# A change to a kernel

A Trainium2 kernel in raw Bass. Each change is traced through the code before it is run; then its result is given, and at the end why.

## The inputs

From the reference program:

~~~python
D_MODEL = 1024
BATCH = 1
SEQ = 512
DEPTH = 2
N_MIXERS = 2
N_HGRN_LAYERS = (DEPTH + 1) // 2
N_ATTN_LAYERS = DEPTH // 2
HGRN_EXPAND = 128
HGRN_HEADS = D_MODEL // HGRN_EXPAND
HGRN_KEY_DIM = HGRN_EXPAND
HGRN_VAL_DIM = D_MODEL // HGRN_HEADS
HGRN_QK_WIDTH = HGRN_HEADS * HGRN_KEY_DIM
HGRN_V_WIDTH = HGRN_HEADS * HGRN_VAL_DIM
HGRN_IN_WIDTH = 2 * HGRN_QK_WIDTH + 2 * HGRN_V_WIDTH
HGRN_CHUNK = 64
ATTN_HEAD_DIM = 128
DILATED_GROUPS = ((128, 1), (512, 4), (2048, 16))
HEADS_PER_GROUP = 4
N_GROUPS = len(DILATED_GROUPS)
ATTN_HEADS = HEADS_PER_GROUP * N_GROUPS
ATTN_WIDTH = ATTN_HEADS * ATTN_HEAD_DIM
ROPE_THETA = 10000.0
D_FF = ((8 * D_MODEL // 3 + 255) // 256) * 256
NORM_EPS = 1e-6
DEPTH_2 = 1
D_RNN = D_MODEL
RG_HEADS = 4
RG_BLOCK = D_RNN // RG_HEADS
RG_C = 8.0
CONV4_WIDTH = 4
D_CONV = D_MODEL
CONV3_WIDTH = 3
D_FF_2 = ((8 * D_MODEL + 3 * 256 - 1) // (3 * 256)) * 256
PLE_DIM = 256
EPS = 1e-6
W_IN = sum(IN_SPLITS)
_drawn_inputs = setup_inputs
def setup_inputs(seed=0):
    out = dict(first_inputs(seed))
    for name, value in second_inputs(seed + 1).items():
        if name != "x":
            out[name + "_2"] = value
    return out
def setup_inputs(seed=0):
    import zlib
    import numpy as np
    out = dict(_drawn_inputs(seed))
    spreads = {}
    factors = {'hgrn_out_norm': 3.08,
     'b_rg_r_2': 61.482,
     'b_rg_i_2': 32.893,
     'g_ple_2': 7.301,
     'norm_ffn': 3.586,
     'attn_w_qkv': 3.229,
     'attn_w_out': 3.226}
    for name, (base, spread) in spreads.items():
        noise = np.random.default_rng([zlib.crc32(name.encode()), seed]).standard_normal(out[name].shape)
        drawn = base * np.exp(spread * noise) if base else spread * noise
        out[name] = __import__('jax').numpy.asarray(drawn.astype(out[name].dtype))
    for name, factor in factors.items():
        out[name] = (out[name] * factor).astype(out[name].dtype)
    return out
~~~

## The kernel

This version passes the check below. Parts that the changes do not touch are left out, as marked.

~~~python
from contextlib import ExitStack
import itertools
import numpy as np
import concourse.bass as bass
from concourse import mybir
F32 = mybir.dt.float32
F32R = mybir.dt.float32r
U8 = mybir.dt.uint8
ALU = mybir.AluOpType
ACT = mybir.ActivationFunctionType
AX_X = mybir.AxisListType.X
P = 128
S = 512
# ... lines 14 to 17 left out
TT = S // P
HG = 8
AH = 12
GH = 4
# ... lines 22 to 25 left out
CUT = 32
# ... lines 27 to 41 left out
def panel_plan():
    at, first = 0, {}
    for name, n in (("f", 4), ("q", 4), ("i", 4), ("g", 4), ("hgrn_out", 4),
# ... lines 45 to 49 left out
        first[name] = at
        at += n
    first["end"] = at
    return first
def group_plan():
    at, first = 0, {}
    for name, n in (("f", 4), ("q", 4), ("i", 4), ("g", 4), ("hgrn_out", 4),
# ... lines 57 to 61 left out
        first[name] = at
        at += n
# ... lines 64 to 92 left out
class Chain:
    def __init__(self, eng, sem):
        self.eng, self.sem, self.base, self.k, self.i, self.per = eng, sem, 0, 0, None, 0
    def now(self):
        return self.base + self.k if self.i is None else self.per * self.i + (self.base + self.k)
    def step(self, ins):
        ins.then_inc(self.sem, 1)
        self.k += 1
    def settle(self):
        self.eng.wait_ge(self.sem, self.now())
    def link(self, ins):
        self.step(ins)
# ... lines 105 to 107 left out
        self.k, self.i, self.per = 0, i, per
# ... lines 109 to 115 left out
def build(nc, wall, x_t, p_t, vecs_d, ident_d, cs_d, lmask_d, amask_d, sel_d, out_t):
    with ExitStack() as ctx:
# ... lines 118 to 146 left out
        mst = sb("mst", [P, AH, TT])
        lst = sb("lst", [P, AH, TT])
# ... lines 149 to 177 left out
        aqk = place("aqk", "a", 0, [P, 2 * AH, S])
        av = place("av", "a", 24, [P, 3, TT, S])
        o_raw = place("o_raw", "a", 0, [P, AH, S])
        ao_hi = place("ao_hi", "a", 12, [P, AH, S], F32R)
        ao_lo = place("ao_lo", "a", 24, [P, AH, S], F32R)
        cs = place("cs", "a", 36, [P, 2, S])
        rot = place("rot", "a", 38, [P, 2, S])
        s_ab = [place("s_a", "a", 40, [P, TT, P]), place("s_b", "a", 41, [P, TT, P])]
        av_moved = [place(f"av_moved{n}", *(("un", n - 2) if n // 2 else ("a", 42 + n)), [P, S]) for n in range(TT)]
# ... lines 187 to 209 left out
        PB = [ctx.enter_context(nc.psum_tensor(f"bank{i}", [P, S], F32)) for i in range(8)]
# ... lines 211 to 293 left out
        blocks_turned = sem("blocks_turned")
        v2_taken = sem("v2_taken")
        v_moved = sem("v_moved")
# ... lines 297 to 342 left out
            eng.wait_ge(s, value)
            eng.sem_inc(waits_apart, 1)
        def vec(first, j):
            return vecs[:, first + j:first + j + 1]
        def vec_i(first, i, step, s):
            return vecs[:, bass.ds(i * step + (first + s), 1)]
        def span_of(l):
            return 1 << (l - 1)
        def decay_at(p, l):
            m = span_of(l)
            if m == 1:
                return forget[:]
            at = 2 * S - 4 * S // m
            return decay[p % 2][:, at:at + 2 * S // m]
        def halves_of(t, l):
            m = span_of(l)
            b = t.rearrange("p (n c) -> p n c", c=2 * m)
            return b[:, :, 0:m], b[:, :, m:2 * m]
        def later_half(t, l):
            m = span_of(l)
            return t.rearrange("p (a n c) -> p a n c", a=2 * TT, c=2 * m)[:, :, :, m:2 * m]
        def level_mask(l):
            m = span_of(l)
            t = lmask[:, LEVELS.index(m), :].rearrange("p (a n c) -> p a n c", a=1, c=2 * m)[:, :, :, m:2 * m]
            return t.to_broadcast([P, 2 * TT, P // (2 * m), m])
        def level_bank(l):
            return PB[5 + l % 2]
        def ends_of(p, l):
            t = decay_at(p, l).rearrange("p (n two) -> p n two", two=2)
            to = [P, S // span_of(l), span_of(l)]
            return t[:, :, 0:1].to_broadcast(to), t[:, :, 1:2].to_broadcast(to)
        def late_head(p, l):
            if l == 4 and p:
                return 2 * p - 2
            if l == 0 and p > 1:
                return 2 * p - 3
        def tail_bank(hd):
            return PB[5] if hd == HG - 1 else PB[7]
        def root_bank(hd):
            return PB[6] if hd == HG - 1 else MS
        def key_bank(hd):
            return PB[hd - 1] if hd >= HG - 2 else tail_bank(hd)
        def root_of(hd):
            return rstd if hd == HG - 1 else rstd2
        def keys_turned(hd):
            t = decay[0][:, 0:3 * P].rearrange("p (c d) -> p c d", d=P)
            return t if hd == HG - 1 else k_endt
        def states_of(hd):
            t = decay[0][:, S:S + 3 * P].rearrange("p (c d) -> p c d", d=P)
            return t if hd == HG - 1 else state
        def score_bank(hd):
            return PB[5] if hd < GH else PB[5 + hd % 2]
        def turn_bank(hd):
            return PB[7] if hd < GH or hd % 2 == 0 else MS
        def weigh_bank(hd):
            return PB[7] if hd < GH else PB[(4, 5, 6, 7, 2, 3, 2, 3)[hd - GH]]
        def factor_bank(hd):
# ... lines 400 to 405 stand in the diff
            t = PB[5 + g][0:GH, :]
            return by_residue(t, g) if g else in_order(t)
        def in_order(t, g=1):
            if g == 2:
                return t.rearrange("p (a b r) -> p a b r", b=TT, r=TT)
            return t.rearrange("p (a r) -> p a r", r=TT)
        def lrow(g):
            return ssq[0:GH, :] if g == 2 else sq[0:GH, g, :]
        def by_four(t):
            return t.rearrange("p (a r) -> p r a", r=TT)
        def by_residue(t, g=1):
            if g == 2:
# ... lines 418 to 424 stand in the diff
            return (PB[6], PB[7]) if (g, t) == (0, 2) else (PB[0], PB[1]) if (g, t) == (0, 3) else pair(GRP[f"a{g}"] + t)
        def rg_banks(q):
            return [PB[n] for n in ((4, 5), (6, 7), (0, 1), (2, 3))[q]]
        def tokens(t):
            return slice(t * S // 2, (t + 1) * S // 2)
        def part_bank(t, c):
            return PB[5 + c] if t else pair(GRP["gate"] + 3)[c]
        def sum_bank(t):
            return PB[7] if t else MS
        def ple_banks(q):
            return (PB[5], PB[6]) if q == 2 else pair(GRP["ple"] + q)
        def rx_banks(t):
            return [PB[n] for n in ((0, 1), (2, 3), (6, 7), (4, 5))[t]]
        block = ctx.enter_context(nc.Block())
        @block.sync
        def _(sp):
            def load_panels(a, b):
                n = (b - a) // 2
                with sp.Fori(0, n) as i:
                    for s in range(2):
                        sp.wait_ge(lo_ready, i * 2 + (a + s - 1))
                        sp.dma_start(raw[:, (a + s) % 2, :], wall[i * 2 + (a + s)]).then_inc(raw_loaded[(a + s) % 2], 16)
                if (b - a) % 2:
                    sp.wait_ge(lo_ready, b - 2)
                    sp.dma_start(raw[:, (b - 1) % 2, :], wall[b - 1]).then_inc(raw_loaded[(b - 1) % 2], 16)
            x_v = x_t.rearrange("(k p) s -> p k s", p=P)
            def first_weights(n):
                a, b = FIRST_PIECES[n]
                for p in range(2):
                    sp.dma_start(first_raw[p][:, a * HALF:b * HALF], wall[MIX[p]][:, a * HALF:b * HALF])\
                        .then_inc(first_loaded[p][n], 16)
            sp.dma_start(h[:, 0, :], x_v[:, 0, :]).then_inc(x0_loaded, 16)
            first_weights(0)
            sp.dma_start(h[:, 1, :], x_v[:, 1, :]).then_inc(x_loaded[0], 16)
            first_weights(1)
            for j in range(1, KC // 2):
                sp.dma_start(h[:, 2 * j:2 * j + 2, :], x_v[:, 2 * j:2 * j + 2, :]).then_inc(x_loaded[j], 16)
                first_weights(j + 1)
            for n in range(2, 4):
                sp.dma_start(raw[:, n % 2, :], wall[MIX[n]]).then_inc(raw_loaded[n % 2], 16)
            sp.dma_start(ident[:], ident_d).then_inc(const_loaded, 16)
            sp.dma_start(amask[:], amask_d).then_inc(const_loaded, 16)
            sp.dma_start(lmask_f[:], lmask_d).then_inc(const_loaded, 16)
            sp.wait_ge(consts_ready, 2)
            for a in (0, FAC_LO):
                sp.dma_start(sel[a:a + GH, :, :], sel_d).then_inc(const_loaded, 16)
            for n in range(4, HOUT):
                sp.wait_ge(lo_ready, n - 1)
                sp.dma_start(raw[:, n % 2, :], wall[MIX[n]]).then_inc(raw_loaded[n % 2], 16)
            load_panels(HOUT, PAN["a0"] + 2)
            sp.wait_ge(panel_done, PAN["a0"])
            sp.dma_start(cs[:], cs_d).then_inc(cs_loaded, 16)
            load_panels(PAN["a0"] + 2, PAN["attn_out"] + 2)
            sp.wait_ge(pv_done, GH)
            sp.wait_ge(qk_ready, 12)
            for n in range(TT):
                sp.wait_ge(v2_taken, n + 1)
                for b in range(TT if n < TT - 1 else 2):
                    sp.dma_start(av_moved[n][CUT * b:CUT * (b + 1), :], av[b::TT, 2, n, :])                        .then_inc(v_moved if n < TT - 1 else last_v_moved, 16)
# ... lines 484 to 487 left out
            for p in range(PAN["ple"], PAN["end"]):
                at = PAN["end"] - 1 if p == PAN["ple"] else p - 1
                sp.wait_ge(lo_ready, p - 1)
                sp.dma_start(raw[:, p % 2, :], wall[at]).then_inc(raw_loaded[p % 2], 16)
# ... lines 492 to 501 left out
        def _(pool):
            def lo(p, s, i=None):
                q = p if i is None else i * 2 + p
                pool.wait_ge(hi_ready, q + 1)
                for k in range(PANEL // S):
                    c = slice(k * S, (k + 1) * S)
# ... lines 508 to 517 left out
            def lo_piece(p, a, b):
# ... lines 519 to 521 left out
                for k in range(a, b):
                    c = slice(k * S, (k + 1) * S)
# ... lines 524 to 526 left out
            def out_pieces(p, a, b):
# ... lines 528 to 530 left out
                for k in range(a, b):
                    c = slice(k * S, (k + 1) * S)
# ... lines 533 to 558 left out
            for n, (a, b) in enumerate(FIRST_PIECES):
                for p in range(2):
                    pool.wait_ge(first_hi, 2 * n + p + 1)
                    c = slice(a * HALF, b * HALF)
# ... lines 563 to 610 left out
        def _(act):
# ... lines 612 to 614 left out
            def conv(p, i=None, step=2):
# ... lines 616 to 620 left out
                else:
                    act.wait_ge(raw_loaded[s], i * (8 * step) + 16 * (p // 2))
                    act.wait_ge(panel_done, i * step + (p - 1))
# ... lines 624 to 649 left out
            def norm_scale(m):
# ... lines 651 to 658 left out
                ch.step(af(rstd[:], MS[:], ACT.Ln, bias=eps[:, 0:1], scale=1.0 / DM))
                if m == 0:
                    ch.step(af(rcol[:, 0:TT], PB[5][:, 0:TT], ACT.Ln, bias=eps[:, 0:1], scale=1.0 / DM))
# ... lines 662 to 665 left out
            def column_scale():
                act.wait_ge(columns_done, 1)
                bank = PB[5][:, 0:2 * TT * CUT].rearrange("p (k c) -> p k c", c=CUT)
                af(rcol[:], bank[:, :, 0], ACT.Copy).then_inc(columns_scaled, 1)
# ... lines 670 to 765 left out
            def root_log(hd):
# ... lines 767 to 769 left out
                ch.step(af(root_of(hd)[:], root_bank(hd)[:], ACT.Ln, bias=eps[:, 0:1], scale=1.0 / P))
# ... lines 771 to 773 left out
            def tail(hd, step):
                if step == 0:
                    keys_by_token(hd)
                elif step == 2:
                    head_squares(hd)
                elif step == 3 and hd >= SPLIT_HEADS:
# ... lines 780 to 818 left out
            def exps(hd):
                act.wait_ge(max_ready, hd + 1)
                r = 4 * (hd % 2)
                for n in range(TT):
                    s_n = scores_of(hd)[:, n, :] if hd < 2 * GH else blocks_of(hd)[:, n * CUT:(n + 1) * CUT]
                    ins = af(s_n, s_n, ACT.Exp, bias=cols[:, r + 1, n:n + 1], scale=ATT_SCALE,
                             accum_out=lst[:, hd, n:n + 1])
                    if hd < GH and n:
                        ins = af(s_ab[1][:, n, :], s_ab[1][:, n, :], ACT.Exp, bias=cols[:, r + 1, n:n + 1],
                                 scale=ATT_SCALE, accum_out=cols[:, r + 3, n:n + 1])
                ins.then_inc(p_ready, 1)
            def turned(hd):
                act.wait_ge(pt_done, hd + 1)
                if hd < GH:
                    af(pt_b[:, 1:TT, :], MS[:, P:S].rearrange("p (n c) -> p n c", c=P), ACT.Copy)
                af(turned_scores(hd), turn_bank(hd)[:].rearrange("p (n c) -> p n c", c=P), ACT.Copy)\
                    .then_inc(pt_ready, 1)
            def halves(g, t):
                for c in range(2):
                    bank = qk_banks(g, t)[c]
                    act.wait_ge(qk_ready, 4 * g + t)
                    af(rot[0:64, c, :], bank[64:128, :], ACT.Copy)
                    af(rot[64:128, c, :], bank[0:64, :], ACT.Copy).then_inc(rot_ready, 1)
            def values(g, c):
# ... lines 843 to 849 left out
                ins = af(av[:, g, c, :], token_bank(2 + g, c)[:], ACT.Copy, scale=rcol[:, k:k + 1])
                if g == 2:
                    ins.then_inc(v2_taken, 1)
                    if c % 2:
                        act.wait_ge(v2_taken, c + 1)
                        act.sem_inc(group_free, 1)
                        if c == TT - 1:
                            for b in range(2, TT):
                                act.dma_start(av_moved[c][CUT * b:CUT * (b + 1), :], av[b::TT, 2, c, :])                                    .then_inc(last_v_moved, 16)
# ... lines 859 to 884 left out
            for g in (1, 2):
                for t in range(4):
                    p, hd = PAN[f"a{g}"] + t, 4 * (g - 1) + t
                    act.wait_ge(panel_done, p + 1)
                    if hd:
                        turned(hd - 1)
# ... lines 891 to 894 left out
            turned(7)
# ... lines 896 to 928 left out
            for hd in range(6, AH):
# ... lines 930 to 1060 left out
        def _(dve):
# ... lines 1062 to 1201 left out
            def take_products(p, a):
                n = 2 * STEPS * p + a
                dve.wait_ge(lev_done, n + 1)
                bank = PB[5 + a][:].rearrange("p (n c) -> p n c", c=P)
                s3 = scores[(2 * p + a) % 4][:].rearrange("p (n c) -> p n c", c=P)
                own = lmask[:, len(LEVELS):len(LEVELS) + 1, :].to_broadcast([P, TT, P])
                nc.vector.copy_predicated(s3, own, bank).then_inc(lev_free, 1)
            def take_level(p, l):
# ... lines 1210 to 1212 left out
                bank = level_bank(l)[:].rearrange("p (a n c) -> p a n c", a=2 * TT, c=span_of(l))
                nc.vector.copy_predicated(later_half(scores_of_pair[p % 2][:], l), level_mask(l), bank)\
                    .then_inc(lev_free, 2)
            def chunk_states(hd):
                bank, to = tail_bank(hd), states_of(hd)
# ... lines 1218 to 1222 left out
                ch.link(cp(to[:, 0, :], bank[:, 0:P]))
                for c in range(1, 3):
                    ins = stt(to[:, c, :], to[:, c - 1, :], ends[:, c:c + 1], bank[:, c * P:(c + 1) * P],
# ... lines 1226 to 1249 left out
            def tail(p, hd, step):
                if step == 1:
                    chunk_states(hd)
                elif step == (2 if p < PAIRS - 1 else 3):
# ... lines 1254 to 1278 left out
            ch.step(ins)
            cp(sel_r[:], sel[:]).then_inc(sel_ready, 1)
            ch.settle()
            for p in range(PAIRS):
                for l in range(STEPS):
                    if l == 0:
                        take_products(p, 0)
                        take_products(p, 1)
                    else:
                        fold_queries(p, l)
                        take_level(p, l)
                    if p:
                        tail(p, 2 * p - 2 + l // 4, l % 4)
                        if l == (1 if p < PAIRS - 1 else 2):
                            gate_in(p - 1)
                        if p == PAIRS - 1 and l == 6:
                            gate_in(p)
                    if l == 5 and p:
                        head_normed(2 * p - 2)
                    if l == 1 and p > 1:
                        head_normed(2 * p - 3)
                    if p < PAIRS - 1:
                        if l == 2:
                            forget_in(p + 1)
                        elif l == 3:
                            forgets(p + 1)
                        elif l == 5:
                            keys(p + 1)
                            query_in(p + 1)
                        elif l == 7:
                            first_decay(p + 1)
            chunk_states(HG - 2)
            chunk_states(HG - 1)
            head_normed(HG - 3)
            head_taken(HG - 2)
            head_taken(HG - 1)
            last_made(HG - 2)
            last_made(HG - 1)
            last_lower(HG - 2)
            last_lower(HG - 1)
            residual(PAN["hgrn_out"], GRP["hgrn_out"], 1, 0, 1)
            ffn(0, 1, 1)
            def rotate(g, t):
                for c in range(2):
                    j = (t // 2) * AH + GH * g + 2 * (t % 2) + c
                    dve.wait_ge(rot_ready, 2 * (4 * g + t) + c + 1)
                    bank = qk_banks(g, t)[c][:]
                    ch.step(tt(bank, bank, cs[:, 0, :], ALU.mult))
                    ch.link(tt(rot[:, c, :], rot[:, c, :], cs[:, 1, :], ALU.mult))
                    if g:
                        ins = tt(by_tile(aqk[:, j, :]), by_four(bank), by_four(rot[:, c, :]), ALU.add)
                    else:
                        ins = tt(aqk[:, j, :], bank, rot[:, c, :], ALU.add)
                ins.then_inc(qk_ready, 1)
                dve.wait_ge(qk_ready, 4 * g + t + 1)
                dve.sem_inc(group_free, 1)
            def spread(k, n=TT):
                return amask[:, k:k + 1, :].to_broadcast([P, n, P])
            def maxima(hd):
                r = 4 * (hd % 2)
# ... lines 1339 to 1346 stand in the diff
                    bank = score_bank(hd)[:, 0:TT * CUT].rearrange("p (n c) -> p n c", c=CUT)
                    mask = amask[:, 2:3, 0:CUT].to_broadcast([P, TT, CUT])
                else:
                    mask = spread(0)
                ch.step(tt(s_h, bank, mask, ALU.add))
                if hd < GH:
                    prev = PB[6][:, P:S].rearrange("p (n c) -> p n c", c=P)
                    ch.step(tt(s_ab[1][:, 1:TT, :], prev, spread(1, TT - 1), ALU.add))
                ch.settle()
                ch.step(nc.vector.tensor_reduce(mst[:, hd, :], s_h, AX_X, ALU.max))
                if hd < GH:
                    ch.link(nc.vector.tensor_reduce(cols[:, r + 3, 1:TT], s_ab[1][:, 1:TT, :], AX_X, ALU.max))
                    ch.step(tt(mst[:, hd, 1:TT], mst[:, hd, 1:TT], cols[:, r + 3, 1:TT], ALU.max))
                ch.settle()
                ts(cols[:, r + 1, :], mst[:, hd, :], -ATT_SCALE, None, ALU.mult).then_inc(max_ready, 1)
            def head_sums(hd):
                r = 4 * (hd % 2)
                dve.wait_ge(p_ready, hd + 1)
                if hd < GH:
                    ch.step(tt(lst[:, hd, 1:TT], lst[:, hd, 1:TT], cols[:, r + 3, 1:TT], ALU.add))
            def attended(hd):
                dve.wait_ge(pv_done, hd + 1)
                g = hd // GH
                if g == 0:
# ... lines 1371 to 1385 stand in the diff
                ins = tt(cs[:, a, :], cs[:, a, :], rstd[:], ALU.mult)
            ch.link(ins)
            for t in range(4):
                rotate(0, t)
            for g in (1, 2):
                for t in range(4):
                    hd = 4 * (g - 1) + t
                    rotate(g, t)
                    if hd:
                        head_sums(hd - 1)
                    maxima(hd)
                    if 0 < hd <= GH:
                        attended(hd - 1)
            nc.vector.memset(fac[:].bitcast(F32), 0.0).then_inc(fac_zeroed, 1)
            head_sums(7)
            for b in range(TT):
                rows = slice(CUT * b, CUT * (b + 1))
                ins = cp(amask[rows, 2, 0:CUT], amask[rows, 0, rows])
# ... lines 1404 to 1419 stand in the diff
                ch.link(tt(in_order(trow[:], g), in_order(trow[:], g), row_bank(g), ALU.max))
            for g in range(3):
                ins = tt(in_order(erow[:, g, :], g), row_bank(g), in_order(trow[:], g), ALU.subtract)
            ins.then_inc(row_diff, 1)
            head_sums(10)
            head_sums(11)
            ch.settle()
            dve.sem_inc(sums_ready, 1)
            turned(10)
            turned(11)
            dve.wait_ge(row_exp, 1)
            dve.wait_ge(lrows_done, 1)
            for g in range(3):
                tt(in_order(lrow(g), g), row_bank(g), in_order(erow[:, g, :], g), ALU.mult).then_inc(lrow_ready, 1)
            dve.wait_ge(lrow_ready, 3)
            ch.link(tt(trow[:], lrow(0), lrow(1), ALU.add))
            ch.link(tt(trow[:], trow[:], lrow(2), ALU.add))
            ch.link(nc.vector.reciprocal(trow[:], trow[:]))
            for g in range(3):
                tt(erow[:, g, :], erow[:, g, :], trow[:], ALU.mult).then_inc(fac_made, 1)
            for hd in (6, 7):
                attended(hd)
            for g in range(3):
                dve.wait_ge(fac_upper, g + 1)
                tt(fac[FAC_LO:FAC_LO + GH, g, :], erow[:, g, :], fac[0:GH, g, :].bitcast(F32), ALU.subtract)\
                    .then_inc(fac_ready, 1)
            def weighted(hd):
                dve.wait_ge(fac_done, hd + 1)
                dve.wait_ge(oraw_ready, hd + 1)
                bank = factor_bank(hd)[:]
                tt(bank, o_raw[:, hd, :], bank, ALU.mult).then_inc(prod_ready, 1)
            for first in (0, 6):
                weighted(first)
                for hd in range(first, first + 6):
                    if hd + 1 < first + 6:
                        weighted(hd + 1)
                    dve.wait_ge(aohi_ready, hd + 1)
                    tt(ao_lo[:, hd, :], factor_bank(hd)[:], ao_hi[:, hd, :].bitcast(F32), ALU.subtract)\
                        .then_inc(ao_ready, 1)
            residual(PAN["attn_out"], GRP["attn_out"], 2, 2, 3)
            ffn(1, 3, 3)
            dve.wait_ge(r4_ready, 1)
            ch.link(tt(sq[:, 0, :], rstd2[:], rstd2[:], ALU.mult))
            tt(sq[:, 0, :], sq[:, 0, :], PB[5][:], ALU.mult).then_inc(t5_ready, 1)
            dve.wait_ge(r5_ready, 1)
            ch.link(tt(rstd[:], rstd[:], rstd2[:], ALU.mult))
            dve.sem_inc(rstd_ready, 1)
            def rx_scale(t):
                dve.wait_ge(panel_done, PAN["rx"] + t + 1)
                for c in range(2):
                    b = rx_banks(t)[c][:]
                    tt(b, b, rstd[:], ALU.mult).then_inc(rx_scaled, 1)
            def rx_taps(t):
                dve.wait_ge(rx_scaled, 2 * t + 2)
                dve.wait_ge(rx_tapped, 2 * t + 2)
                for tap in range(3):
                    d = 3 - tap
                    for c in range(2):
# ... lines 1478 to 1482 left out
                        else:
                            ch.step(ins)
# ... lines 1485 to 1500 left out
            for j in range(KC):
# ... lines 1502 to 1504 left out
                ch.step(tt(sq[:, s, :], pair(g)[1][:], ssq2[:], ALU.mult))
# ... lines 1506 to 1517 left out
            def scan(k):
# ... lines 1519 to 1521 left out
                ch.step(nc.vector.tensor_tensor_scan(rr[:, k, :], rr[:, k, :], x4[:, k, :], 0.0, ALU.mult, ALU.add))
            for j in range(KC):
# ... lines 1524 to 1534 left out
                ch.step(stt(cc[:, j, :], un[:, s, :], 1.0, cc[:, j, :], ALU.add, ALU.mult))
# ... lines 1536 to 1563 left out
            for q in range(3):
# ... lines 1565 to 1572 left out
                for j in (2 * q, 2 * q + 1):
                    gated(j, j, slice(0, S))
                for j in (2 * q, 2 * q + 1):
# ... lines 1576 to 1582 left out
                    last_gain(j, j, slice(0, S))
# ... lines 1584 to 1612 left out
        def _(pe):
            def mm(out, lhsT, rhs, start=True, stop=True):
                return nc.tensor.matmul(out, lhsT, rhs, start=start, stop=stop, skip_group_check=True)
            def at(c, i, step):
                return c if i is None else i * step + c
            def panel(p, g, x_hi, x_lo, i=None, pstep=2, gstep=2, ks=tuple(range(KC)), first=True, last=True,
# ... lines 1619 to 1622 left out
                pe.wait_ge(hi_ready, at(p + 1, i, pstep))
                if first and free:
                    pe.wait_ge(*free)
                elif first:
                    pe.wait_ge(group_free, at(g + 1, i, gstep))
                if late:
                    ks, last_k, last = ks[:-1], ks[-1], False
                for n, k in enumerate(ks):
# ... lines 1631 to 1636 left out
                    for c in range(2):
                        mm(banks[c][:], w[0][:, n, c * P:(c + 1) * P], x_hi[:, k, :], first and n == 0, False)
                        mm(banks[c][:], w[0][:, n, c * P:(c + 1) * P], x_lo[:, k, :], False, False)
# ... lines 1640 to 1643 left out
                pe.wait_ge(lo_ready, at(p + 1, i, pstep))
                for c in range(2):
                    for n, k in enumerate(ks):
                        ins = mm(banks[c][:], w[1][:, n, c * P:(c + 1) * P], x_hi[:, k, :], False,
                                 last and n == nk - 1)
                if late:
                    pe.wait_ge(inputs[0], inputs[1] + last_k + 1)
                    for c in range(2):
                        for a, (v, x) in enumerate(((w[0], x_hi), (w[0], x_lo), (w[1], x_hi))):
                            ins = mm(banks[c][:], v[:, nk - 1, c * P:(c + 1) * P], x[:, last_k, :], False, a == 2)
                ins.then_inc(panel_done, 1)
            def first_panels():
                w = [[t.rearrange("p (k c) -> p k c", c=HALF) for t in (first_whi[p], first_wlo[p])] for p in range(2)]
                def products(a, k, x):
                    for p in range(2):
                        if k in FIRST_CUTS and x is not u_lo:
                            pe.wait_ge((first_hi, first_lo)[a], 2 * FIRST_CUTS.index(k) + p + 1)
                        for c in range(2):
                            ins = mm(pair(p)[c][:], w[p][a][:, k, c * P:(c + 1) * P], x[:, k, :],
# ... lines 1663 to 1695 left out
            def by_tokens(p0, g, n_th, tile_of, beside=None):
                for s in range(2):
# ... lines 1698 to 1701 left out
                    for t in range(TT):
# ... lines 1703 to 1706 left out
                        for n in range(4):
                            k = 4 * s + n
                            for a, (x, v) in enumerate(((u_hi, w[0]), (u_lo, w[0]), (u_hi, w[1]))):
                                ins = mm(token_bank(n_th, t)[:], tile_of(x[:, k, :], t), v[:, n, :], k == 0 and a == 0,
# ... lines 1711 to 1717 left out
            def norm(m):
                if 0 < m < 6:
                    for a, bank in enumerate((MS, PB[5]) if m == TWIN else (MS,)):
                        pe.wait_ge(sum_split, splits_before(m) + a + 1)
                        mm(bank[:], ones_r[:], sum_hi[a][:], True, False)
                        ins = mm(bank[:], ones_r[:], sum_lo[a][:], False, True)
                else:
                    pe.wait_ge(sum_added, SQ0[m] + KC)
                    ins = mm(MS[:], ones[:], ssq[:])
                if m == 0:
                    for t in range(TT):
                        ins = mm(PB[5][:, t:t + 1], near(ssq, t), ones[:, 0:1])
                ins.then_inc(ms_ready, 1)
            def token_columns():
                pe.wait_ge(rstd_ready, 3)
                for k in range(2 * TT):
                    tile_of = (near, far)[k // TT]
                    ins = nc.tensor.transpose(PB[5][:, k * CUT:(k + 1) * CUT], tile_of(rstd[0:CUT, :], k % TT),
                                              ident[0:CUT, 0:CUT])
                ins.then_inc(columns_done, 1)
            def last_sum(t):
                pe.wait_ge(sum_added, SQ0[7] + 6)
                mm(sum_bank(t)[:, tokens(t)], ones[:], ssq[:, tokens(t)], True, False)
                for c in range(2):
                    pe.wait_ge(sq_ready, SQ0[7] + 6 + 2 * t + c + 1)
                    ins = mm(sum_bank(t)[:, tokens(t)], ones[:], sq8[:, 6 + c, tokens(t)], False, c == 1)
                ins.then_inc(ms_ready, 1)
            def last_gates(p, g):
                w = [t[:, p % 2, :].rearrange("p (k c) -> p k c", c=HALF) for t in (w_hi, w_lo)]
                def part(t, c, k, v, x, first, last):
                    return mm(part_bank(t, c)[:, tokens(t)], v[:, k, c * P:(c + 1) * P], x[:, k, tokens(t)], first, last)
# ... lines 1749 to 1767 left out
            def near(t, n):
                return t[:, n * P:(n + 1) * P]
# ... lines 1770 to 1776 left out
            for n in range(WARM):
                ins = mm(near(PB[5], n % TT), ones[:], ones[:])
            first_panels()
            for t in range(2):
                by_tokens(2 + 2 * t, 2 + 2 * t, t, near)
            def k_step(n, k, x_hi, x_lo):
# ... lines 1783 to 1787 left out
                for c in range(2):
                    for a, (v, x) in enumerate(((w[0], x_hi), (w[0], x_lo), (w[1], x_hi))):
                        ins = mm(pair(n)[c][:], v[:, k, c * P:(c + 1) * P], x[:, k, :], k == 0 and a == 0,
# ... lines 1791 to 1797 left out
            def early_late(bank, k, q, m, b, col):
                early, late = slice(2 * m * b, 2 * m * b + m), slice(2 * m * b + m, 2 * m * (b + 1))
                return mm(bank[early, col + m * b:col + m * (b + 1)], k[:, early], q[:, late])
            def level(p, l, a):
# ... lines 1802 to 1815 left out
                for c in range(TT * a, TT * a + TT):
                    if l == 0:
                        for b in range(P // CUT):
                            at = slice(CUT * b, CUT * (b + 1))
                            ins = mm(near(PB[5 + a], c - TT * a)[at, at], near(key[p % 2], c)[:, at], near(q, c)[:, at])
                    elif span_of(l) >= LEAST_BLOCK:
                        for b in range(P // (2 * span_of(l))):
                            ins = early_late(near(level_bank(l), c // 2), near(key[p % 2], c), near(q, c),
                                             span_of(l), b, (c % 2) * P // 2)
                    else:
                        for b in range(P // CUT):
                            at, to = slice(CUT * b, CUT * (b + 1)), c * P // 2 + b * CUT // 2
                            ins = mm(level_bank(l)[at, to:to + CUT // 2], near(key[p % 2], c)[:, at],
                                     halves_of(near(q, c)[:, at], l)[1])
                ins.then_inc(lev_done, 1)
            def keys_by_token(hd):
# ... lines 1832 to 1836 left out
                for c in range(TT - 1):
                    ins = nc.tensor.transpose(near(key_bank(hd), c), near(key[hd // 2 % 2], TT * (hd % 2) + c), ident[:])
                ins.then_inc(ket_done, 1)
            def chunk_states(hd):
# ... lines 1841 to 1843 left out
                for c in range(TT - 1):
                    ins = mm(near(tail_bank(hd), c), keys_turned(hd)[:, c, :], near(val[:, c, :], hd))
                ins.then_inc(kv_done, 1)
            def outputs(hd):
# ... lines 1848 to 1850 left out
                bank = tail_bank(hd)
                for c in range(TT):
                    ins = mm(near(bank, c), near(val[:, c, :], hd), near(scores[hd % 4], c), True, c == 0)
                    if c:
                        ins = mm(near(bank, c), states_of(hd)[:, c - 1, :], near(q_dec[hd // 2 % 2], TT * (hd % 2) + c),
                                 False, True)
                ins.then_inc(o_done, 1)
            def mean_squares(hd):
                if 0 < hd < HG - 1:
                    pe.wait_ge(oh_ready, hd)
                if hd < SPLIT_HEADS:
                    pe.wait_ge(osq_split, hd + 1)
                    mm(root_bank(hd)[:], ones_r[:], sum_hi[1][:], True, False)
                    mm(root_bank(hd)[:], ones_r[:], sum_lo[1][:], False, True).then_inc(oms_done, 1)
                else:
                    pe.wait_ge(osq_ready, hd + 1)
                    mm(root_bank(hd)[:], ones[:], sq[:, hd % 2, :]).then_inc(oms_done, 1)
            def tail(hd, step):
                if step == 0:
                    keys_by_token(hd)
                elif step == 1:
                    chunk_states(hd)
                elif step == 2:
# ... lines 1874 to 1893 left out
                        panel_slice(6 + n // KC, n % KC)
            keys_by_token(HG - 2)
            keys_by_token(HG - 1)
            out_step(HOUT, 4)
            chunk_states(HG - 2)
            chunk_states(HG - 1)
            out_step(HOUT + 1, 0)
            outputs(HG - 2)
            out_step(HOUT + 1, 1)
            outputs(HG - 1)
            out_step(HOUT + 1, 2)
            mean_squares(HG - 2)
            mean_squares(HG - 1)
            out_step(HOUT + 1, 3)
            out_step(HOUT + 1, 4)
            for n, k in ((HOUT, 5), (HOUT + 1, 5), (HOUT, 6), (HOUT, 7), (HOUT + 1, 6), (HOUT + 1, 7)):
                out_step(n, k)
            panel(HOUT + 2, HOUT + 2, o_hi, o_lo)
            panel(HOUT + 3, HOUT + 3, o_hi, o_lo)
            ffn(0, 1)
            def score(hd):
                pe.wait_ge(qk_ready, 4 * (hd // GH + 1))
                if hd == 0:
                    pe.wait_ge(v_ready, 1)
                if hd:
                    pe.wait_ge(max_ready, hd if hd <= GH else hd - 1)
                q, k = aqk[:, hd, :], aqk[:, AH + hd, :]
                for n in range(TT):
                    if hd >= 2 * GH:
                        for b in range(TT):
                            ins = mm(score_bank(hd)[CUT * b:CUT * (b + 1), CUT * n:CUT * (n + 1)], near(q, n)[:, b::TT],
                                     near(k, n)[:, b::TT])
                        continue
                    ins = mm(near(score_bank(hd), n), near(q, n), near(k, n))
                    if hd < GH and n:
                        ins = mm(near(PB[6], n), near(q, n), near(k, n - 1))
                ins.then_inc(s_done, 1)
            def turn(hd):
                pe.wait_ge(p_ready, hd + 1)
                if 0 < hd <= GH:
                    pe.wait_ge(oraw_ready, hd)
                elif hd:
                    pe.wait_ge(pt_ready, hd - 1)
                for n in range(TT):
                    ins = nc.tensor.transpose(near(turn_bank(hd), n), scores_of(hd)[:, n, :], ident[:])
                    if hd < GH and n:
                        ins = nc.tensor.transpose(near(MS, n), s_ab[1][:, n, :], ident[:])
                ins.then_inc(pt_done, 1)
            def weigh(hd):
                g, c = hd // GH, (hd % GH) * P
                bank = weigh_bank(hd)
                pe.wait_ge(v_ready, g + 1)
                if g < 2:
                    pe.wait_ge(pt_ready, hd + 1)
                else:
                    pe.wait_ge(blocks_turned, hd - 2 * GH + 1)
                    pe.wait_ge(v_moved, 16 * TT * (TT - 1))
# ... lines 1951 to 1957 stand in the diff
            def rows(src, done):
                for g in range(3):
                    for n in range(TT):
                        ins = nc.tensor.transpose(PB[5 + g][0:GH, n * P:(n + 1) * P],
                                                  src[:, GH * g:GH * (g + 1), n], ident[:])
                ins.then_inc(done, 1)
            def factor(hd):
                pe.wait_ge(fac_ready, hd // GH + 1)
                if hd < 4:
                    pe.wait_ge(oraw_ready, 2 * GH)
                else:
                    pe.wait_ge(ao_ready, hd - 3)
                mm(factor_bank(hd)[:], sel_r[:, hd % GH, :], fac[:, hd // GH, :]).then_inc(fac_done, 1)
            panel(PAN["a0"], GRP["a0"], u_hi, u_lo, inputs=(u_ready, KC * 2))
            panel(PAN["a0"] + 1, GRP["a0"] + 1, u_hi, u_lo, m=2)
            panel(PAN["a0"] + 2, GRP["a0"] + 2, u_hi, u_lo, banks=qk_banks(0, 2), free=(group_free, GRP["a0"] + 2))
            token_columns()
            panel(PAN["a0"] + 3, GRP["a0"] + 3, u_hi, u_lo, banks=qk_banks(0, 3), free=(qk_ready, 1))
            by_tokens(PAN["a0"] + 4, GRP["a0"] + 4, 2, near)
            for t in range(4):
                panel(PAN["a1"] + t, GRP["a1"] + t, u_hi, u_lo)
                if t:
                    turn(t - 1)
                score(t)
                if t:
                    weigh(t - 1)
            def beside_a2(n):
                if n == 1:
                    weigh(3)
            for t in range(4):
                panel(PAN["a2"] + t, GRP["a2"] + t, u_hi, u_lo, beside=beside_a2 if t == 1 else None)
                turn(t + 3)
                score(t + 4)
            def beside_v1(s, t):
                if (s, t) == (0, 3):
                    turn(7)
                    score(8)
                    score(9)
                elif (s, t) == (1, 2):
                    score(10)
                    score(11)
                elif (s, t) == (1, 3):
                    pe.wait_ge(max_ready, AH)
                    pe.wait_ge(pt_ready, 2 * GH)
                    rows(mst, mrows_done)
            def beside_v2(s, t):
                if (s, t) == (0, 1):
                    pe.wait_ge(row_diff, 1)
                    pe.wait_ge(sums_ready, 1)
                    rows(lst, lrows_done)
                elif (s, t) == (0, 3):
                    pe.wait_ge(lrow_ready, 3)
                elif (s, t) == (1, 0):
                    for hd in (4, 5, 6, 7):
                        weigh(hd)
                elif (s, t) == (1, 1):
                    pe.wait_ge(sel_ready, 1)
# ... lines 2015 to 2024 left out
            p, g, cuts = PAN["attn_out"], GRP["attn_out"], (range(0, 6), range(6, AH))
# ... lines 2026 to 2052 left out
            for s in range(2):
# ... lines 2054 to 2056 left out
                for q in range(4):
# ... lines 2058 to 2060 left out
                    for c in range(2):
                        for n in range(2):
                            k = 2 * q + n
                            for a, (v, x) in enumerate(((w[0], x4_hi), (w[0], x4_lo), (w[1], x4_hi))):
                                ins = mm(rg_banks(q)[c][:], v[:, k, c * P:(c + 1) * P], x[:, k, :],
# ... lines 2066 to 2075 left out
            for q in range(4):
                if q != 2:
                    pe.wait_ge(group_free, GRP["ple"] + q + 1)
                for c in range(2):
                    j = 2 * q + c
                    for k in range(2):
                        for a, (v, x) in enumerate(((w[0], p_hi), (w[0], p_lo), (w[1], p_hi))):
                            ins = mm(ple_banks(q)[c][:], v[:, k, j * P:(j + 1) * P], x[:, k, :],
# ... lines 2084 to 2091 left out
            for _ in range(9):
                mm(part_bank(0, 0)[:, 0:P], ones[:], ones[:])
# ... lines 2094 to 2100 left out
def _panels(i):
# ... lines 2102 to 2116 left out
    aw, gw = AH * P, GH * P
# ... lines 2118 to 2152 left out
    return np.eye(P, dtype=np.float32), cs.astype(np.float32), lmask, amask.astype(np.float32), sel
# ... lines 2154 to 2170 left out
~~~

## The check

Each version is built for the chip and then run in the instruction-level simulator with its race detector on. The run must end, and the outputs must be finite and agree with the reference within bounds. A version can fail by a data race, a semaphore race, a deadlock, NaN or inf, wrong values, a read of memory that it has not written, or a refusal by the build. The simulator fills memory that was never written with NaN and refuses most reads of bytes that still belong to an earlier tile. The race detector takes semaphore waits and drains, with what follows from them, as order. Queue order serves between TensorE's matmuls and transposes, except in the row-tile case below; on another engine it does not order a compute instruction's write after an earlier compute instruction's read, whatever the distance. It also counts as data races, when nothing orders them, two engines on one PSUM bank and 32-partition quadrant, reads included; two matmuls from different row tiles of one tiling mode into one bank and quadrant; and two Pool instructions in which different Q7 cores both read or both write the same 16 partitions, the cores being counted from each operand's start partition. A wait on an engine's compute instruction covers its earlier compute instructions. Most reads of SBUF or PSUM bytes last written under another tensor's name are refused, padding included.

## Change 1, to the kernel above

~~~diff
--- before.py
+++ after.py
@@ -400,6 +400,8 @@
             return PB[(5, 6, 7, 4)[hd % 4]]
         def scores_of(hd):
             return s_ab[0 if hd < GH else hd % 2]
+        def blocks_turned_of(hd):
+            return aqk[:, AH + hd, 0:TT * CUT]
         def turned_scores(hd):
             return pt_a[:] if hd < GH else aqk[:, AH + hd, :].rearrange("p (n c) -> p n c", c=P)
         def row_bank(g):
@@ -418,7 +420,8 @@
                 return t.rearrange("p (r b a) -> p a b r", r=TT, b=TT)
             return t.rearrange("p (r a) -> p a r", r=TT)
         def blocks_of(hd):
-            return s_ab[hd % 2][:].rearrange("p n c -> p (n c)")[:, 0:TT * CUT]
+            at = hd // 2 % 2 * TT * CUT
+            return s_ab[hd % 2][:].rearrange("p n c -> p (n c)")[:, at:at + TT * CUT]
         def by_tile(t):
             return t.rearrange("p (r a) -> p r a", r=TT)
         def qk_banks(g, t):
@@ -1339,8 +1342,6 @@
                 s_h = scores_of(hd)[:]
                 dve.wait_ge(s_done, hd + 1)
                 bank = score_bank(hd)[:].rearrange("p (n c) -> p n c", c=P)
-                if hd >= 2 * GH + 2:
-                    dve.wait_ge(blocks_turned, hd - 2 * GH - 1)
                 if hd >= 2 * GH:
                     ch.settle()
                     s_h = blocks_of(hd).rearrange("p (n c) -> p n c", c=CUT)
@@ -1371,15 +1372,10 @@
                     cp(o_raw[:, hd, :], weigh_bank(hd)[:]).then_inc(oraw_ready, 1)
                 else:
                     cp(in_order(o_raw[:, hd, :], g), by_residue(weigh_bank(hd)[:], g)).then_inc(oraw_ready, 1)
-            def cleared(hd):
-                ch.step(nc.vector.memset(turned_scores(hd), 0.0))
             def turned(hd):
                 dve.wait_ge(p_ready, hd + 1)
                 ch.settle()
-                for b in range(TT):
-                    rows = slice(CUT * b, CUT * (b + 1))
-                    ins = nc.vector.transpose(turned_scores(hd)[rows, :, rows], blocks_of(hd)[rows, :])
-                ins.then_inc(blocks_turned, 1)
+                nc.vector.transpose(blocks_turned_of(hd), blocks_of(hd)).then_inc(blocks_turned, 1)
             dve.wait_ge(cs_loaded, 16)
             dve.wait_ge(rstd_ready, 3)
             for a in range(2):
@@ -1404,16 +1400,12 @@
             ch.step(ins)
             maxima(8)
             maxima(9)
-            cleared(8)
             head_sums(8)
             turned(8)
-            maxima(10)
-            cleared(9)
             head_sums(9)
             turned(9)
+            maxima(10)
             maxima(11)
-            cleared(10)
-            cleared(11)
             dve.wait_ge(mrows_done, 1)
             ch.link(cp(trow[:], PB[5][0:GH, :]))
             for g in (1, 2):
@@ -1951,7 +1943,13 @@
                 for n in range(TT):
                     if (hd, n) == (2 * GH, TT - 1):
                         pe.wait_ge(last_v_moved, 16 * TT)
-                    ins = mm(near(bank, n), (av_moved[n] if g == 2 else av[:, g, n, :])[:, c:c + P], turned_scores(hd)[:, n, :], True, g > 0 or n == 0)
+                    if g == 2:
+                        for b in range(TT):
+                            at = slice(CUT * b, CUT * (b + 1))
+                            ins = mm(near(bank, n)[:, at], av_moved[n][at, c:c + P],
+                                     blocks_turned_of(hd)[at, CUT * n:CUT * (n + 1)])
+                        continue
+                    ins = mm(near(bank, n), av[:, g, n, c:c + P], turned_scores(hd)[:, n, :], True, g > 0 or n == 0)
                     if g == 0 and n:
                         ins = mm(near(bank, n), av[:, g, n - 1, c:c + P], pt_b[:, n, :], False, True)
                 ins.then_inc(pv_done, 1)
~~~

### Trace

1. The diff, hunk by hunk.
 - `blocks_turned_of(hd)` is new: `aqk[:, AH + hd, 0:TT * CUT]`, 128 partitions by 128 fp32.
 - `blocks_of(hd)` moves from columns 0:128 of `s_ab[hd % 2]` to columns `at:at+128`, with `at = hd // 2 % 2 * 128`.
 - `maxima` loses `dve.wait_ge(blocks_turned, hd - 2 * GH - 1)` for heads 10 and 11.
 - `cleared` is removed. `turned` on VectorE becomes one transpose, `blocks_of(hd)` into `blocks_turned_of(hd)`, incrementing `blocks_turned` by 1.
 - The call order on VectorE changes: `maxima(10)` now follows `turned(9)`, and the four `cleared` calls go.
 - `weigh` for g == 2 replaces one K=128 matmul per n by four matmuls over `at = slice(32*b, 32*b+32)`, then `continue`.

2. `blocks_of` ranges. Head 8: 8//2%2 = 0, `s_a` columns 0:128. Head 9: `s_b` 0:128. Head 10: 10//2 = 5, 5%2 = 1, so `s_a` 128:256. Head 11: `s_b` 128:256. The tile holds 4*128 = 512 columns, so all fit. Does `exps` follow? It uses `blocks_of(hd)[:, n * CUT:(n + 1) * CUT]` and so moves too. In bounds, and the four ranges are disjoint.

3. The removed wait in `maxima`. Formerly head 10 overwrote the bytes that `turned(8)` read. Now head 10 writes 128:256, which `turned(8)` does not read. Who touched those columns last? Head 6's full `s_a` was read by TensorE in `turn(6)`. `maxima(10)` waits `s_done` 11, incremented by `score(10)`, which TensorE issues after `turn(6)` and `turn(7)`; a wait on an engine's compute instruction covers its earlier compute instructions. ScalarE's `exps(6)` came before `turn(6)` through `p_ready`. The removal is closed by `dve.wait_ge(s_done, hd + 1)`.

4. The `cols` reuse: `r = 4 * (hd % 2)`, so heads 8 and 10 share `cols[:, 1, :]`. `maxima(10)` writes it after `head_sums(8)`, whose `dve.wait_ge(p_ready, hd + 1)` means `exps(8)` has read it. `maxima(11)` follows `head_sums(9)`, which waits `p_ready` 10. Ordered.

5. Can the new call order deadlock? `score(10)` waits `max_ready` 9 and `score(11)` waits 10; `maxima(8)` and `maxima(9)` are issued first and need `s_done` 9 and 10, which depend on `score(8)` and `score(9)`. `turned(8)` and `turned(9)` need `p_ready` 9 and 10, produced by `exps` after `max_ready` 9 and 10. `maxima(10)` then needs `s_done` 11, whose `score(10)` needs `max_ready` only up to 9. No cycle in the printed lines; part of ScalarE's loop `for hd in range(6, AH)` is left out.

6. The new transpose. VectorE works on 32x32 blocks, as the Trainium skill's VectorE page states, so a [128,128] operand becomes sixteen independent blocks. Input row block b, column block n holds queries of residue b by keys of residue b in tile n. The output at the same block position holds keys by queries. Both operands start at partition 0, are fp32 and lie in SBUF. Destination bytes: `aqk[:, AH+8, 0:128]` held head 8's keys, read by `score(8)`. `turned(8)` waits `p_ready` 9, which follows `max_ready` and `s_done`, so that read is finished. The bytes are written under the name `aqk`, and `weigh` reads them under that name. Closed.

7. With `cleared` gone, are columns 128:512 of `aqk[:, AH+hd, :]` still read for g == 2? `weigh` now reads only `blocks_turned_of(hd)[at, CUT*n:CUT*(n+1)]`, inside 0:128. The remaining columns keep old keys that this path does not read. No stale read.

8. Values in `weigh`. For n and b, the stationary operand is `av_moved[n][32b:32b+32, c:c+128]`, so K = 32 and M = 128. The moving operand is `[32b:32b+32, 32n:32n+32]`, and the output is `near(bank, n)[:, 32b:32b+32]`. Earlier, the cleared matrix was block diagonal, with block b at rows and columns 32b. Columns 32b:32b+32 of that product equal exactly this K=32 product. Each new matmul starts and stops, and columns are disjoint. Its `first_mm` clears only bits in the bank, not data, so finished neighbouring columns survive. Arithmetic agrees.

9. Where do these matmuls sit in the array? Both operands start at partition 32b with 32 rows, and the TensorE page of the Trainium skill takes the row tile from that start partition. Thus b = 0, 1, 2, 3 lie in row tiles 0, 32, 64, 96. The output starts at partition 0 with 128 partitions, so every one writes all four quadrants. For head 8, `weigh_bank(8)` is entry 4 of the tuple, `PB[2]`. At n = 0: b=0 writes columns 0:32, b=1 32:64, b=2 64:96, b=3 96:128, all in `PB[2]`. At n = 3 the columns are 384:512 of that bank.

10. Does anything separate b = 0 from b = 1? The inner body has only `ins = mm(...)`; no wait, no increment. The single increment, `ins.then_inc(pv_done, 1)`, comes after all sixteen. The conditional `pe.wait_ge(last_v_moved, 16 * TT)` at n = 3 for head 8 stands on a DMA, so it does not order the b matmuls against each other. Is queue order enough? The check grants it between TensorE instructions except across row tiles of one tiling mode in one bank and quadrant, and the PSUM page says that different row tiles may not access the same bank at the same time, with software left to synchronize them. Disjoint columns do not help, since the clash is per bank and quadrant. The pair b=0, b=1 at n=0 is therefore unordered.

11. Did the old form avoid this? It used 128 contraction rows, one row tile. The printed `score`, `level` and `early_late` matmuls also contract over all 128 partitions and vary only the output start partition, which selects column tiles. The new loop is the only printed place where row tiles alternate into one bank. Heads 9, 10 and 11 repeat it in `PB[3]`, `PB[2]`, `PB[3]`.

12. Weighing. The buffer moves, the removed wait, the call order, the transpose and the arithmetic hold on the printed lines. The four row tiles written back to back into one bank and the same quadrants, with no semaphore between, occur on every schedule and first at head 8, n = 0. The forecast is a data race in PSUM, reported by the race detector, although the numbers themselves would agree.

Verdict before the run: it fails with a data race (chance of passing: 5 in 100).

### Result

The version failed with a data race.

~~~text
PsumBankConflict: PSUM bank conflict (core 0): PE WRITE(bank2) and the earlier PE WRITE(bank2) both use PSUM bank 2, partitions 0-31, and nothing orders them: the earlier instruction is PE instruction #4657 and engine PE is only synchronized with PE instructions through #4641. PSUM collision: two Tensor Engine matmuls from different row tiles (stationary operands at SBUF partitions 0 and 32, tiling mode 32x128) write the same PSUM bank quadrant (partitions 0-127 and 0-127) without ordering. The PE array runs different row tiles of one tiling mode concurrently; on trn2 this is NRT error 1004 (PSUM_COLLISION) at 4 or more fp32 columns per matmul and silently wrong sums at 1-2 columns.
Prior Instruction I-8155 :  PE Matmult wait:S[v_moved]>=192 out=[dt.float32@bank2_set:[[512, 128], [1, 32]]] in=[dt.float32@aqk_75_set+10240:[[12288, 32], [1, 32]], dt.float32@av_moved0_84_set:[[512, 32], [1, 128]]] start_tensor_calc=True stop_tensor_calc=True tile_size=(32, 128) tile_position=(0, 0) 
Current Instruction I-8156 :  PE Matmult out=[dt.float32@bank2_set+32:[[512, 128], [1, 32]]] in=[dt.float32@aqk_75_set+403456:[[12288, 32], [1, 32]], dt.float32@av_moved0_84_set+16384:[[512, 32], [1, 128]]] start_tensor_calc=True stop_tensor_calc=True tile_size=(32, 128) tile_position=(32, 0) 
~~~

## Trying a fix

Steps 9 and 10 already found this fault: instructions I-8155 and I-8156 are head 8, n = 0, b = 0 and b = 1, at tile positions (0, 0) and (32, 0), both writing bank2. A repair must supply a completion wait wherever the row tile changes.

~~~diff
--- before.py
+++ after.py
@@ -293,4 +293,5 @@
         pt_ready = sem("pt_ready")
         blocks_turned = sem("blocks_turned")
+        row_tile_done = sem("row_tile_done")
         v2_taken = sem("v2_taken")
         v_moved = sem("v_moved")
@@ -1941,13 +1942,17 @@
                     pe.wait_ge(blocks_turned, hd - 2 * GH + 1)
                     pe.wait_ge(v_moved, 16 * TT * (TT - 1))
-                for n in range(TT):
-                    if (hd, n) == (2 * GH, TT - 1):
-                        pe.wait_ge(last_v_moved, 16 * TT)
-                    if g == 2:
-                        for b in range(TT):
-                            at = slice(CUT * b, CUT * (b + 1))
+                if g == 2:
+                    for b in range(TT):
+                        at = slice(CUT * b, CUT * (b + 1))
+                        if b:
+                            pe.wait_ge(row_tile_done, (TT - 1) * (hd - 2 * GH) + b)
+                        for n in range(TT):
+                            if (hd, b, n) == (2 * GH, 0, TT - 1):
+                                pe.wait_ge(last_v_moved, 16 * TT)
                             ins = mm(near(bank, n)[:, at], av_moved[n][at, c:c + P],
                                      blocks_turned_of(hd)[at, CUT * n:CUT * (n + 1)])
-                        continue
+                        ins.then_inc(row_tile_done if b < TT - 1 else pv_done, 1)
+                    return
+                for n in range(TT):
                     ins = mm(near(bank, n), av[:, g, n, c:c + P], turned_scores(hd)[:, n, :], True, g > 0 or n == 0)
                     if g == 0 and n:
~~~

With b outermost, each row tile finishes its four matmuls before the next starts: the waits count 1 to 3 for head 8 and 10 to 12 for head 11, and TensorE alone raises the semaphore. Heads 8 and 10 share PB[2], heads 9 and 11 PB[3]; their order likely rests on left-out waits for the bank's reader. Further risks are one more semaphore and a fault elsewhere in the new transpose that the conflict hid. A pass is likely. Chance of passing: 85 in 100.

The patched version passed the check.

The pass confirms that a completion wait at each change of row tile within a head clears the conflict. It cures the fault and keeps the change whole; the patched version was not run on a chip. "each row tile finishes its four matmuls before the next starts" holds only within a head: from b = 3 to the next head's b = 0 the loop has no wait on `row_tile_done`, and the banks differ. So "must supply a completion wait wherever the row tile changes" was too strict: order is needed only where the row tiles share a bank and quadrant. The reuse of a bank by heads 8 and 10 was left to a guess at left-out waits. For the matmuls alone, if the heads are weighed in order, head 9's waits on `row_tile_done` also cover head 8's matmuls, which come earlier on TensorE; the order after the bank's reader stands in lines left out. Given up: head 8's nine matmuls with b > 0 and n < 3 now follow the `last_v_moved` wait.

## Why change 1 failed

The rule that decides the case stands in the check's statement and on the Trainium skill's PSUM page: different row tiles of one tiling mode may not write one bank and quadrant at the same time, and software must synchronize them. Before the change each group-2 matmul contracted over all 128 partitions, so no row tiles alternated.

The fault would likely show on a chip too. The PSUM page measures error 1004 at four or more fp32 columns per matmul, and these write 32. This kernel on a chip: not run.

The trace in hindsight. The forecast was right, and steps 9 and 10 decided it. The result confirms the bank, the pair and the row tiles. The message's offsets agree: aqk 10240 = 20*512, and 403456 - 10240 = 32*12288. `v_moved` at 192 = 16*4*3 fits too.

Step 5 rested partly on ScalarE lines left out, and said so. The patched version keeps the shifted `blocks_of`, the removed wait, the new call order, the single transpose and the sixteen K=32 products per head. Its pass bears out steps 2 to 8 together under the check, though no run tested any of these hunks alone.

To carry over. When a full-height matmul is split along the contraction into partition slices, check whether slices in different row tiles of one tiling mode write the same PSUM bank and quadrant with no completion wait or drain between them; disjoint output columns and TensorE queue order do not order them.
